# A change to a kernel

A Trainium2 kernel in raw Bass. Each change is traced through the code before it is run; then its result is given, and at the end why.

## The inputs

From the reference program:

~~~python
D_MODEL = 1024
BATCH = 1
SEQ = 1024
DEPTH = 1
CHUNK = 64
Q_BLOCK = 128
SGU_CHUNK = 128
HEAD_DIM = 64
D_ATTN = D_MODEL // 2
N_ATTN_HEADS = D_ATTN // HEAD_DIM
D_SGU = D_MODEL // 2
SGU_GROUP_DIM = 64
N_SGU_GROUPS = D_SGU // SGU_GROUP_DIM
D_MIX = D_ATTN + D_SGU
D_IN = 3 * D_ATTN + N_ATTN_HEADS + 2 * D_SGU
D_FF = -(-8 * D_MODEL // (3 * 256)) * 256
EPS = 1e-6
CTX_LEN = 256
GRID_W = 64
N_HEADS = 16
N_KV_HEADS = 4
GROUP = N_HEADS // N_KV_HEADS
HEAD_DIM_2 = D_MODEL // N_HEADS
ATTN_WIDTH = N_HEADS * HEAD_DIM_2
KV_WIDTH = N_KV_HEADS * HEAD_DIM_2
WINDOW = 128
ROPE_BASE = 10000.0
CONV_WIDTH = D_MODEL
CONV_SIZE = 3
N_EXPERTS = 16
EXPERT_FF = D_MODEL
CAPACITY_FACTOR = 2
N_MOD = 6
IN_WIDTH = ATTN_WIDTH + 2 * KV_WIDTH + 3 * CONV_WIDTH + 2 * D_MODEL
NEG_INF = -1e30
_drawn_inputs = setup_inputs
def setup_inputs(seed=0):
    out = dict(first_inputs(seed))
    for name, value in second_inputs(seed + 1).items():
        if name != "x":
            out[name + "_2"] = value
    return out
def setup_inputs(seed=0):
    import zlib
    import numpy as np
    out = dict(_drawn_inputs(seed))
    spreads = {}
    factors = {'sgu_ln_g': 4.874,
     'sgu_ln_b': 8.0,
     'ctx_2': 20.699,
     'b_mod_2': 3.038,
     'norm1_g_2': 7.39,
     'attn_sink_2': 8.0,
     'norm2_g_2': 51.621,
     'final_norm_g_2': 7.518,
     'c_ctx_2': 5.181,
     'w_proj_attn_2': 3.121}
    for name, (base, spread) in spreads.items():
        noise = np.random.default_rng([zlib.crc32(name.encode()), seed]).standard_normal(out[name].shape)
        drawn = base * np.exp(spread * noise) if base else spread * noise
        out[name] = jnp.asarray(drawn.astype(out[name].dtype))
    for name, factor in factors.items():
        out[name] = (out[name] * factor).astype(out[name].dtype)
    return out
~~~

## The kernel

This version passes the check below. Parts that the changes do not touch are left out, as marked.

~~~python
from contextlib import ExitStack
import numpy as np
import concourse.bass as bass
from concourse import mybir
F32 = mybir.dt.float32
F32R = mybir.dt.float32r
U32 = mybir.dt.uint32
ALU = mybir.AluOpType
ACT = mybir.ActivationFunctionType
AX = mybir.AxisListType
KB = 256
EPS = 1e-6
NEG = -1.0e30
NT = 8
SLAB = 204.25
AR0 = 48
SHARED = {
    "pe_once": "f_acc vec_turned kc_acc ws_turned sg_acc top_turned top_reversed tn_turned pc_acc",
    "act_once": "act_in kc_out_a ws_out_a sink_exp",
# ... lines 20 to 29 stand in the diff
    "high": "x_high at_high zu_high xn2_high h_high md_high tn_high o2_high y_high m2_high xe_high hb_high",
    "low": "x_low at_low zu_low xn2_low h_low o2_low y_low m2_low hb_low xe_low md_low tn_low",
    "s_acc": "s1_acc s2_acc", "s_max": "s1_max s2_max", "s_exp": "s1_exp s2_exp",
# ... lines 33 to 40 left out
    "load8": "cb_in0 e_raw9 wd_in0 xr_in0", "load9": "cb_in1 e_raw10 wd_in1 xr_in1",
    "load0": "x_in0 h_in0 q_in0", "load10": "cs_in ws_in wd_in2 k_in", "mod0": "mod_raw0 wd_in3 y_back0", "mod1": "mod_raw1 wd_in4 y_back1", "ln_dma": "ln_in wd_in5 grow_in",
# ... lines 43 to 48 stand in the diff
class Marks:
    def __init__(self, new_sem):
# ... lines 51 to 61 left out
    def then_inc(self, sem, by):
        return self
class Engine:
    def __init__(self, name, e, marks):
        self.name, self.e, self.marks, self.seen = name, e, marks, {}
        self.turn, self.freed, self.kept = 0, [None] * 8, ()
    def did(self, name, *key):
        return self._counted(name, key, 1)
    def landed(self, name, *key):
        return self._counted(name, key, 16)
# ... lines 72 to 78 left out
    def wait_ge(self, name, *key):
        m = self.marks
        if self.e is None:
            return
        value = m.value[(name, *key)] if key or name[-1] != "~" else m.counted(name)
        sem = m.sem(name)
        if self.seen.get(sem.name, 0) < value:
            self.e.wait_ge(sem, value)
            self.seen[sem.name] = value
# ... lines 88 to 94 left out
    def take(self, b, *freed_by):
        if self.freed[b]:
            self.wait_ge(*self.freed[b])
        self.freed[b] = freed_by
# ... lines 99 to 104 left out
    def tensor_tensor(self, o, a, b, op):
        return Unsent() if self.e is None else self.e.tensor_tensor(o, a, b, op)
# ... lines 107 to 136 left out
    def dma_start(self, o, i):
        return Unsent() if self.e is None else self.e.dma_start(o, i)
# ... lines 139 to 152 left out
def tile128(i):
    return slice(i * 128, (i + 1) * 128)
# ... lines 155 to 162 left out
):
    ctx = ExitStack()
    with ctx:
# ... lines 166 to 169 left out
        x1_dram, x2_dram, xh_dram, xa_dram, y_dram, sa_dram, sc_dram = (
            nc.dram_tensor(f"{n}_scratch", [1024, 1024], F32, kind="Internal").ap()
# ... lines 172 to 322 left out
        bank_of = {}
        def feat_group(pe, n, mt, h, rhs, sem, key, freed_by, ready=None):
            H, L = w_split(n)
            b = pe.bank(*freed_by)
            bank_of[(sem, *key)] = b
            pe.wait_ge("w_low", n)
            c = tile128(mt)
            for k in range(8):
                if ready:
                    pe.wait_ge(*ready(k))
# ... lines 333 to 345 left out
        def ps(sem, *key):
            return PS[:, bank_of.get((sem, *key), 0), :]
# ... lines 348 to 595 left out
        S1 = [[ar(80 + 8 * j + 4 * a, 1024) for a in range(2)] for j in range(2)]
# ... lines 597 to 796 left out
        x1 = ar(96, 8, 1024)
# ... lines 798 to 973 left out
        def merge_act(act):
            act.wait_ge("sg_out", 7)
            for i in range(NT):
# ... lines 977 to 979 left out
            for i in range(0, NT, 2):
# ... lines 981 to 983 left out
            for i in range(NT):
                act.wait_ge("zu_turned", i)
                act.activation(mz[0][:, :, tile128(i)], turned("zu_turned", i), ACT.Copy).then_inc(*act.did("zu_high", i))
            for c in range(2):
                w_high(act, W_O + c + 2)
                for i in range(NT):
                    if c and i >= 4:
                        xn_high(act, "B11", i - 4)
                        xn_high(act, "B21", i - 4)
# ... lines 993 to 998 stand in the diff
                        root_of(act, ssum[:, 0:4], "x1", 0)
                        gu_high(act, 0, "P1")
                        gu_high(act, 0, "P2")
        def x1_mean(dve, h):
            dve.wait_ge("act_junk~", "x1", 4 * h + 3, 1)
            sums4(dve, 4 * h, True)
            mean_of(dve, ssum[:, 4 * h:4 * h + 4], 1024, "x1", h)
        def merge_dve(dve):
# ... lines 1007 to 1017 left out
            for i in range(1, NT, 2):
# ... lines 1019 to 1021 left out
            for i in range(NT):
# ... lines 1023 to 1025 left out
            for c in range(2):
                w_low(dve, W_O + c + 2)
                for i in range(NT):
                    if c and i >= 4:
                        xn_low(dve, "B11", i - 4)
                        xn_low(dve, "B21", i - 4)
                        if i == 4:
                            gu_low(dve, 0, "P6")
                            gu_low(dve, 0, "P7")
                    xs = x1[:, i, half512(c)]
# ... lines 1036 to 1041 stand in the diff
                        for i_ in range(4):
                            xt1_scale(dve, i_)
                        gu_low(dve, 0, "P1")
                        gu_low(dve, 0, "P2")
        def merge_pool(pool):
            pool.wait_ge("zu_low", 7)
            pool.dma_start(x1, x[0].rearrange("(i p) n -> p i n", p=128)).then_inc(*pool.landed("x_again"))
            pool.dma_start(ffn_row, ffn_norm_g[0].partition_broadcast(128)).then_inc(*pool.landed("x_again"))
# ... lines 1050 to 1056 stand in the diff
        modr, modc = ar(96, 6, 128), ar(102, 2, 128)
        biasr, n1r, n2r = ar(99, 6, 128), ar(103, 128), ar(103.5, 128)
# ... lines 1059 to 1141 left out
        GU_ORDER = "P1 P6 P2 P7 P5 P4 P3".split()
        GU_B = {"P1": "B11", "P2": "B21", "P3": "B22", "P4": "T4", "P5": "T1", "P6": "T2", "P7": "T3"}
# ... lines 1144 to 1147 left out
        S_of = {S: ar(144 + 2 * n, 4, 128) for n, S in enumerate(("S1", "S2", "S3", "S4"))}
        ho = [ar(112, 1024), ar(116, 1024)]
        u2, u3 = ar(124, 512), ar(126, 512)
        def xn_source(T, i):
            a, b = half512(0), half512(1)
            return {"B11": x1[:, i, a], "B21": x1[:, i, b], "B22": x1[:, i + 4, b], "T1": x1[:, i, a],
                    "T3": x1[:, i + 4, a], "T2": t2[i], "T4": x1[:, i, b]}[T]
        def xn_ready(T, i):
            if T[0] == "B":
                return "xt1_scaled", i + 4 * (T == "B22")
            return ("xt1_diff_v", i) if T == "T1" else ("xt1_diff_p", T, i)
# ... lines 1159 to 1165 stand in the diff
            dve.wait_ge("xt1_scaled", i + 4)
            dve.wait_ge("xn2_turned", "B11", i)
            dve.tensor_tensor(x1[:, i, 0:512], x1[:, i + 4, 0:512], x1[:, i, 0:512], ALU.subtract).then_inc(*dve.did("xt1_diff_v", i))
        def xn_diff_pool(pool, T, i):
            a, b = half512(0), half512(1)
            pool.wait_ge("xt1_diff_v", i)
            if T == "T3":
                pool.tensor_tensor(x1[:, i + 4, a], x1[:, i + 4, b], x1[:, i + 4, a], ALU.subtract).then_inc(*pool.did("xt1_diff_p", T, i))
            elif T == "T2":
                pool.tensor_tensor(t2[i], x1[:, i + 4, b], x1[:, i, a], ALU.subtract).then_inc(*pool.did("xt1_diff_p", T, i))
            else:
                pool.wait_ge("xt1_diff_p", "T2", i)
                pool.wait_ge("xn2_turned", "B21", i)
                pool.tensor_tensor(x1[:, i, b], t2[i], x1[:, i, b], ALU.subtract).then_inc(*pool.did("xt1_diff_p", T, i))
# ... lines 1180 to 1201 left out
        def gu_high(act, c, P):
            if c == 22:
                return
            m = 7 * c + GU_ORDER.index(P)
            act.wait_ge(f"w_raw{(W_GU + c) % 2}", W_GU + c)
            if P in ("P6", "P7", "P5", "P3"):
                act.wait_ge("gu_sum", c, {"P6": "S2", "P7": "S3", "P5": "S1", "P3": "S4"}[P])
            if m < 8:
                act.wait_ge(*w_done.get(W_O + 2 + m // 4, ("w_low", 0)))
            else:
                act.wait_ge("gu_acc", (m - 8) // 7, GU_ORDER[(m - 8) % 7])
            act.activation(gu_split(c, P)[0], gu_source(c, P), ACT.Copy).then_inc(*act.did("w_high", W_GU + c, P))
        def gu_low(dve, c, P):
            if c == 22:
                return
            H, L = gu_split(c, P)
            dve.wait_ge("w_high", W_GU + c, P)
            dve.tensor_tensor(L, gu_source(c, P), H.bitcast(F32), ALU.subtract).then_inc(*dve.did("w_low", W_GU + c, P))
            if P == "P3":
                dve.named("w_low", W_GU + c)
        def gu_sums(pool, c):
# ... lines 1223 to 1227 left out
            for S, P, a, b, op in (("S1", "P5", a21, a22, ALU.add), ("S2", "P6", S_of["S1"], a11, ALU.subtract),
# ... lines 1229 to 1231 left out
                if S == "S2":
                    pool.wait_ge("gu_sum", c, "S1")
                if S == "S4":
                    pool.wait_ge("gu_sum", c, "S2")
                pool.tensor_tensor(S_of[S], a, b, op).then_inc(*pool.did("gu_sum", c, S))
        def gu_product(pe, c, P):
            H, L = gu_split(c, P)
            Bh, Bl = XN[GU_B[P]]
            if P == "P2":
                bank_of["gu_acc", c, P] = bank_of["gu_acc", c, "P1"]
                pe.wait_ge("gu_silu", c, "s1")
            elif P == "P3":
                bank_of["gu_acc", c, P] = bank_of["gu_acc", c, "P5"]
                pe.wait_ge("gu_up", c, "C22")
            else:
                bank_of["gu_acc", c, P] = pe.bank(*{"P1": ("gu_silu", c, 0), "P6": ("gu_up", c, "U2"), "P7": ("gu_up", c, "U3"),
                                                    "P5": ("gu_up", c, "C12"), "P4": ("gu_up", c, "C21")}[P])
            pe.wait_ge("w_low", W_GU + c, P)
            pe.wait_ge("xn2_low", GU_B[P], 3)
            for k in range(4):
                t = mm3(pe, ps("gu_acc", c, P), (H[:, k, :], L[:, k, :]), (Bh[:, k, :], Bl[:, k, :]),
                        k == 0 and P not in ("P2", "P3"), k == 3, **(dict(skip_group_check=True) if P in ("P2", "P3") else {}))
            t.then_inc(*pe.did("gu_acc", c, P))
            if c == 21 and P in ("P5", "P3"):
                w_done[W_GU + 20 + (P == "P3")] = ("gu_acc", c, P)
        def gu_s1(c):
            return ar(120, 512) if c else sil[1]
        def gu_first(act, c):
            act.wait_ge("gu_acc", c, "P1")
            if c:
                act.wait_ge("gu_up", c - 1, "U2")
            act.activation(gu_s1(c), ps("gu_acc", c, "P1"), ACT.Copy).then_inc(*act.did("gu_silu", c, "s1"))
        def gu_silu0(act, c):
            act.wait_ge("gu_acc", c, "P2")
            if c:
                act.wait_ge("h_out", c - 1, 0)
            act.activation(sil[0], ps("gu_acc", c, "P2"), ACT.Silu).then_inc(*act.did("gu_silu", c, 0))
# ... lines 1269 to 1271 left out
        def gu_u2(dve, c):
            dve.wait_ge("gu_silu", c, "s1")
            dve.wait_ge("gu_acc", c, "P6")
            dve.tensor_tensor(u2, ps("gu_acc", c, "P6"), gu_s1(c), ALU.add).then_inc(*dve.did("gu_up", c, "U2"))
        def gu_u3(dve, c):
            dve.wait_ge("gu_up", c, "U2")
            dve.wait_ge("gu_acc", c, "P7")
            dve.tensor_tensor(u3, ps("gu_acc", c, "P7"), u2, ALU.add).then_inc(*dve.did("gu_up", c, "U3"))
        def gu_c22(dve, c):
            dve.wait_ge("gu_up", c, "U3")
            dve.wait_ge("gu_acc", c, "P5")
            if c >= 2:
                dve.wait_ge(f"h_st{c % 2}", c - 2)
            dve.tensor_tensor(ho[c % 2][:, 512:1024], ps("gu_acc", c, "P5"), u3, ALU.add).then_inc(*dve.did("gu_up", c, "C22"))
        def gu_c21(dve, c):
            dve.wait_ge("gu_acc", c, "P4")
            dve.tensor_tensor(ho[c % 2][:, 0:512], u3, ps("gu_acc", c, "P4"), ALU.subtract).then_inc(*dve.did("gu_up", c, "C21"))
        def gu_c12(dve, c):
            dve.wait_ge("gu_acc", c, "P3")
            if c:
                dve.wait_ge("h_out", c - 1, 1)
            dve.tensor_tensor(sil[1], ps("gu_acc", c, "P3"), u2, ALU.add).then_inc(*dve.did("gu_up", c, "C12"))
        def gu_gated(pool, c):
            for h in range(2):
# ... lines 1296 to 1298 left out
                pool.tensor_tensor(v, v, sil[h], ALU.mult).then_inc(*pool.did("h_out", c, h))
            pool.wait_ge("h_out", c, 1)
# ... lines 1301 to 1326 left out
        t_all, s_all = ar(64, 11, 512), ar(112, 11, 512)
# ... lines 1328 to 1330 left out
        CHUNKS = [(0, 4), (4, 4), (8, 3)]
# ... lines 1332 to 1339 left out
        H_AT = {(P, t): j for j, (P, t, b) in enumerate(H_RING)}
        W_AT = {(P, t): j for j, (P, t, b) in enumerate(W_RING)}
        def dn_step(P, t):
            return 11 * DN_ORDER.index(P) + t
        def h_block(b, t0, nt):
            r0 = 128 * (t0 + 11 * (b[2] == "2"))
            return h_dram[r0:r0 + 128 * nt, half512(int(b[1]) - 1)]
        def w_block(b, t0, nt):
            r0 = 128 * (t0 + 11 * (b[1] == "2"))
            return w_down[0][r0:r0 + 128 * nt, half512(int(b[2]) - 1)]
        def blocks(v):
            return v.rearrange("(t p) n -> p t n", p=128)
        def h_ring_load(sp, j):
# ... lines 1353 to 1357 left out
            sp.dma_start(h_slot[s_], h_block(b, t, 1)).then_inc(*sp.landed(f"h_in{s_}", "d", j))
        def w_ring_load(sp, j):
            (P, t, b), s_ = W_RING[j], ring_slot(j)
            if ring_before(j) is not None:
                P_, t_, _ = W_RING[ring_before(j)]
                sp.wait_ge("h_low", dn_step(P_, t_), "B")
                if P_ == "P1":
                    sp.wait_ge("x2_half", "T1", t_ // 4)
            sp.dma_start(w_slot[s_], w_block(b, t, 1)).then_inc(*sp.landed(f"wd_in{s_}", "d", j))
        def rest_load(sp):
            sp.wait_ge("gu_acc", 21, "P3")
            sp.dma_start(h_rest, h_block("A11", 8, 3).rearrange("(t p) n -> p t n", p=128)).then_inc(*sp.landed("rest_in"))
            sp.dma_start(w_rest, w_block("B22", 8, 3).rearrange("(t p) n -> p t n", p=128)).then_inc(*sp.landed("rest_in"))
        ASIDE = [("S1", 0), ("S1", 1), ("S1", 2), ("S3", 0), ("S2", 0), ("S2", 1), ("S2", 2), ("T3", 0),
# ... lines 1372 to 1376 left out
        def aside_load(sp, S, c):
            n, (t0, m) = ASIDE.index((S, c)), CHUNKS[c]
            if n >= 2:
                sp.wait_ge("x2_half", *ASIDE[n - 2])
            if n == 1:
                sp.wait_ge("w_low", W_GU + 20)
            src = w_block("B12", t0, m) if S == "T3" else h_block({"S1": "A22", "S2": "A11", "S3": "A21"}[S], t0, m)
            sp.dma_start(places_aside[n % 2][:, 0:m, :], blocks(src)).then_inc(*sp.landed(f"aside{n % 2}", S, c))
# ... lines 1385 to 1391 left out
        def w_last_load(sp, t):
# ... lines 1393 to 1396 left out
            sp.dma_start(w_slot[t % 4], w_block("B22", t, 1)).then_inc(*sp.landed(f"wd_in{t % 4}", "last", t))
        def ffn_sp(sp):
# ... lines 1399 to 1407 left out
            sp.wait_ge("rows_st")
            sp.wait_ge("w_low", W_GU + 21)
# ... lines 1410 to 1418 stand in the diff
            sp.wait_ge("gu_acc", 21, "P4")
# ... lines 1420 to 1430 stand in the diff
                    if h_free(j) == n:
                        h_ring_load(sp, j)
# ... lines 1433 to 1436 left out
                if n == SUM_AT["T3", 2]:
                    sp.wait_ge("x2_half", "T3", 2)
# ... lines 1439 to 1442 left out
            w_load(sp, W_V2)
            for t in range(4, 11):
# ... lines 1445 to 1456 stand in the diff
            pe.kept += (bank_of["gu_acc", 0, "P7"],)
            for i in range(4):
                turn_xn(pe, "T4", i)
# ... lines 1460 to 1469 stand in the diff
        def dn_bank(P, i):
            return i + 4 * (P in ("P5", "P3"))
        def down_pe(pe):
            for P in DN_ORDER:
                added = P in ("P2", "P3")
                for t in range(11):
# ... lines 1476 to 1478 left out
                    for i in range(4):
                        b = dn_bank(P, i)
                        if t == 0:
                            pe.take(b, *(("dn_s1", i) if P == "P1" else ("x2_half", DN_TAKEN[P], i)))
# ... lines 1483 to 1490 left out
        def ffn_act(act):
            gu_high(act, 0, "P5")
            root_of(act, ssum[:, 4:8], "x1", 1)
            for P in "P4 P3".split():
                gu_high(act, 0, P)
            gu_first(act, 0)
            gu_silu0(act, 0)
            for T in "T1 B22 T3 T2 T4".split():
# ... lines 1499 to 1501 left out
            act.activation(cc[:, 0, :], vcol(V_C), ACT.Silu).then_inc(*act.did("act_in", "silu_c0"))
            act.activation(cc[:, 1, :], vcol(V_CC), ACT.Silu).then_inc(*act.did("act_in", "silu_c"))
# ... lines 1504 to 1510 stand in the diff
                for P in "P2 P7 P5 P4 P3".split():
                    gu_high(act, c + 1, P)
# ... lines 1513 to 1518 left out
        def added(S, t):
            c = t // 4
            if S in ("T2", "T4", "S4"):
                return f"dn_add_{S[0]}{'0bc'[c]}", S, c
            return "x2_half", S, c
        def dn_source(n, x):
            P, t = DN_ORDER[n // 11], n % 11
            if x == "A":
                if P in ("P5", "P6", "P3"):
                    return s_all[:, t, :], added({"P5": "S1", "P6": "S2", "P3": "S4"}[P], t)
# ... lines 1529 to 1540 left out
        def dn_highs(act, n):
            for x, ring in (("A", hs), ("B", ws)):
                v, ready = dn_source(n, x)
                act.wait_ge(*ready)
                if n >= 4:
                    act.wait_ge("dn_acc", n - 4, 3)
                else:
                    act.wait_ge("gu_acc", 21, "P1" if x == "A" else "P2")
# ... lines 1549 to 1552 left out
        def dn_lows(dve, n):
            for x, ring in (("A", hs), ("B", ws)):
                H, L = ring[n % 4]
                dve.wait_ge("h_high", n, x)
                if x == "B" and n >= 66:
                    dve.scalar_tensor_tensor(L, dn_source(n, x)[0], -1.0, H.bitcast(F32), ALU.mult, ALU.subtract).then_inc(
                        *dve.did("h_low", n, x))
                else:
                    dve.tensor_tensor(L, dn_source(n, x)[0], H.bitcast(F32), ALU.subtract).then_inc(*dve.did("h_low", n, x))
        def ring_rows(at_, P, ring, sem, c):
            t0, m = CHUNKS[c]
            js = [at_[P, t0 + a] for a in range(m)]
            return ring(ring_slot(js[0]), m), [(f"{sem}{ring_slot(j)}", "d", j) for j in js]
        def dn_sum(dve, S, c):
            t0, m = CHUNKS[c]
            sv, tv, aside = s_all[:, t0:t0 + m, :], t_all[:, t0:t0 + m, :], None
            if S != "T1":
                aside = places_aside[ASIDE.index((S, c)) % 2][:, 0:m, :]
# ... lines 1571 to 1577 stand in the diff
                out_, a, b, op, ready = sv, aside, sv, ALU.subtract, [("h_low", dn_step("P5", t0 + m - 1), "A")]
            elif c == 2:
                v, ready = h_rest if S == "S3" else w_rest, [("rest_in",)]
                out_, a, b, op = v, v, aside, ALU.subtract
            else:
                v, ready = ring_rows(H_AT, "P7", h_ring, "h_in", c) if S == "S3" else ring_rows(W_AT, "P7", w_ring, "wd_in", c)
                out_, a, b, op = v, v, aside, ALU.subtract
            for event in ready:
                dve.wait_ge(*event)
            if S != "T1":
                dve.wait_ge(f"aside{ASIDE.index((S, c)) % 2}", S, c)
            dve.tensor_tensor(out_, a, b, op).then_inc(*dve.did("x2_half", S, c))
        def dn_negate(act, c):
            t0, m = CHUNKS[c]
            v = t_all[:, t0:t0 + m, :]
            act.wait_ge("h_low", dn_step("P6", t0 + m - 1), "B")
# ... lines 1594 to 1598 left out
        def dn_squares(act, c, tiles):
            for i in tiles:
                q = SQ_ORDER.index((c, i))
                act.wait_ge("x2_half", SQ_READY[c, i // 4 * 4], i % 4)
# ... lines 1603 to 1634 left out
        def ffn_dve(dve):
            x1_mean(dve, 1)
            gu_low(dve, 0, "P5")
            inverse_of(dve, ssum[:, 4:8], rs8[:, 4:8], "x1", 1)
# ... lines 1639 to 1641 left out
            for P in "P4 P3".split():
                gu_low(dve, 0, P)
            for i in range(4):
                xn_low(dve, "T1", i)
            for T in "B22 T3 T2 T4".split():
                for i in range(4):
                    xn_low(dve, T, i)
            gu_u2(dve, 0)
# ... lines 1650 to 1657 stand in the diff
            for c in range(1, 22):
                qs = mod_at(c)
                gu_u2(dve, c)
                for P in "P1 P6 P2".split():
                    gu_low(dve, c + 1, P)
# ... lines 1663 to 1665 left out
                for P in "P7 P5".split():
                    gu_low(dve, c + 1, P)
                gu_c22(dve, c)
                gu_low(dve, c + 1, "P4")
                for q in qs[1:-2]:
                    mod_add(dve, q)
                if c == 21:
# ... lines 1673 to 1685 stand in the diff
                if c == 19:
                    rows_dve(dve)
# ... lines 1688 to 1705 left out
        def dn_result(dve, what):
            for i in range(4):
                if what == "C11":
                    dve.wait_ge("dn_acc", dn_step("P2", 10), i)
                    dve.wait_ge("x1_back", "first")
                    xs = x2[:, i, half512(0)]
                    dve.tensor_tensor(xs, PS[:, i, :], xs, ALU.add).then_inc(*dve.did("x2_half", "C11", i))
                elif what == "U2":
                    dve.wait_ge("dn_acc", dn_step("P6", 10), i)
                    dve.wait_ge("dn_s1", i)
                    dve.tensor_tensor(dU2[:, i, :], dU2[:, i, :], PS[:, i, :], ALU.subtract).then_inc(*dve.did("x2_half", "U2", i))
                elif what == "U2_in":
                    dve.wait_ge("x2_half", "U2", i)
                    dve.wait_ge("x1_back", "second")
                    xs = x2[:, i, half512(1)]
                    dve.tensor_tensor(xs, xs, dU2[:, i, :], ALU.add).then_inc(*dve.did("x2_half", "U2_in", i))
                elif what == "U3":
                    dve.wait_ge("dn_acc", dn_step("P7", 10), i)
                    dve.wait_ge("x2_half", "U2", i)
                    dve.tensor_tensor(dU3[:, i, :], PS[:, i, :], dU2[:, i, :], ALU.add).then_inc(*dve.did("x2_half", "U3", i))
                elif what == "U3_in":
                    dve.wait_ge("x2_half", "U3", i)
                    dve.wait_ge("x1_back", "last")
                    xs = x2[:, i + 4, half512(1)]
                    dve.tensor_tensor(xs, xs, dU3[:, i, :], ALU.add).then_inc(*dve.did("x2_half", "U3_in", i))
                elif what == "U3_in0":
                    dve.wait_ge("x2_half", "U3", i)
                    dve.wait_ge("x1_back", "last")
                    xs = x2[:, i + 4, half512(0)]
                    dve.tensor_tensor(xs, xs, dU3[:, i, :], ALU.add).then_inc(*dve.did("x2_half", "U3_in0", i))
                elif what == "C22":
                    dve.wait_ge("x2_half", "U3_in", i)
                    xs = x2[:, i + 4, half512(1)]
                    dve.wait_ge("dn_acc", dn_step("P5", 10), i)
                    dve.tensor_tensor(xs, xs, PS[:, i + 4, :], ALU.subtract).then_inc(*dve.did("x2_half", "C22", i))
                elif what == "C21":
                    dve.wait_ge("x2_half", "U3_in0", i)
                    xs = x2[:, i + 4, half512(0)]
                    dve.wait_ge("dn_acc", dn_step("P4", 10), i)
                    dve.tensor_tensor(xs, PS[:, i, :], xs, ALU.add).then_inc(*dve.did("x2_half", "C21", i))
                else:
                    dve.wait_ge("x2_half", "U2_in", i)
                    xs = x2[:, i, half512(1)]
                    dve.wait_ge("dn_acc", 76, i)
                    dve.tensor_tensor(xs, xs, PS[:, i + 4, :], ALU.subtract).then_inc(*dve.did("x2_half", "C12", i))
        def down_dve(dve):
            sums = {n: what for what, n in SUM_AT.items()}
# ... lines 1753 to 1762 stand in the diff
                if n == 37:
                    dve.wait_ge("act_junk~", "cx", 1, 1)
# ... lines 1765 to 1792 left out
                    modulate_dve(dve, n // 2 - 32)
        def row_load(pool, dst, j, c, sem):
# ... lines 1795 to 1800 stand in the diff
            for c in range(22):
                gu_sums(pool, c + 1)
# ... lines 1803 to 1806 left out
                    rows_pool_in(pool)
                if c == 20:
# ... lines 1809 to 1815 stand in the diff
            t0, m = CHUNKS[c]
            if S == "T2":
                pool.wait_ge("h_low", dn_step("P5", t0 + m - 1), "B")
                v, src = t_all[:, t0:t0 + m, :], w_block("B22", t0, m)
            elif S == "T4":
                pool.wait_ge("dn_neg", "T4", c)
                v, src = t_all[:, t0:t0 + m, :], w_block("B21", t0, m)
            else:
                pool.wait_ge("h_low", dn_step("P6", t0 + m - 1), "A")
                v, src = s_all[:, t0:t0 + m, :], h_block("A12", t0, m)
            event = added(S, t0)
            pool.dma_add(v, blocks(src)).then_inc(*pool.landed(*event))
        def down_pool(pool):
            pool.wait_ge("h_low", 12, "B")
            pool.dma_start(x2[:, 0:4, 0:512], x1_dram[0:512, 0:512].rearrange("(i p) n -> p i n", p=128)).then_inc(
# ... lines 1831 to 1840 left out
            pool.dma_start(x2[:, 0:4, 512:1024], x1_dram[0:512, 512:1024].rearrange("(i p) n -> p i n", p=128)).then_inc(
# ... lines 1842 to 1847 left out
            pool.dma_start(x2[:, 4:8, :], x1_dram[512:1024, :].rearrange("(i p) n -> p i n", p=128)).then_inc(
                *pool.landed("x1_back", "last"))
            pool.wait_ge("x2_half", "U3", 3)
            pool.dma_start(sqB, rows_dram[1, 2560:3072].partition_broadcast(128)).then_inc(*pool.landed("sqrow_b"))
# ... lines 1852 to 1872 left out
        def x2_store(pool, i):
            pool.wait_ge("x2_half", *(("C21", i - 4) if i >= 4 else ("C12", i)))
# ... lines 1875 to 1881 left out
        def modulate_pool(pool, i):
            pool.wait_ge("xt2_scaled", i)
            pool.tensor_tensor(x2[:, i, :], x2[:, i, :], sh1row, ALU.add).then_inc(*pool.did("xt2", i))
# ... lines 1885 to 1891 left out
        def md_high(act, what, i, k0):
            act.wait_ge("md_turned", what, i, k0)
            if what == "c":
                act.wait_ge("x2_half", "C21", 3)
# ... lines 1896 to 1911 left out
        def tn_diff_dve(dve, i):
            dve.wait_ge("xt2", i)
            dve.wait_ge("xt2", i + 4)
            dve.wait_ge("md_turned", "x", i, 0)
            dve.tensor_tensor(x2[:, i, 0:512], x2[:, i + 4, 0:512], x2[:, i, 0:512], ALU.subtract).then_inc(*dve.did("tn_diff_v", i))
        def tn_diff_pool(pool, T, i):
            a, b = half512(0), half512(1)
            pool.wait_ge("tn_diff_v", i)
            if T == "T3":
                pool.wait_ge("md_turned", "x", i + 4, 0)
                pool.tensor_tensor(x2[:, i + 4, a], x2[:, i + 4, b], x2[:, i + 4, a], ALU.subtract).then_inc(*pool.did("tn_diff_p", T, i))
            elif T == "T2":
                pool.wait_ge("h_low", 76, "B")
                pool.tensor_tensor(tb[i], x2[:, i + 4, b], x2[:, i, a], ALU.subtract).then_inc(*pool.did("tn_diff_p", T, i))
            else:
                pool.wait_ge("tn_diff_p", "T2", i)
                pool.wait_ge("tn_turned", "T2", i)
                pool.tensor_tensor(tb[i], tb[i], x2[:, i, b], ALU.subtract).then_inc(*pool.did("tn_diff_p", T, i))
# ... lines 1930 to 1932 left out
        def tn_high(act, T, i):
            act.wait_ge("tn_turned", T, i)
            if T == "T2":
                act.wait_ge("tn_turned", "T3", 3)
                act.wait_ge("tn_diff_p", "T2", 3)
            if T == "T4":
                act.wait_ge("tn_turned", "T1", 3)
                act.wait_ge("tn_diff_p", "T4", 3)
# ... lines 1941 to 1979 left out
        def md_turn(pe, i):
            pe.wait_ge("xt2", i)
# ... lines 1982 to 2005 left out
        def st_sum(c):
# ... lines 2007 to 2014 left out
        def st_sums(e, c):
# ... lines 2016 to 2022 left out
            for S, P, a, b, op in (("S1", "P5", a21, a22, ALU.add), ("S2", "P6", SB["S1"], a11, ALU.subtract),
# ... lines 2024 to 2026 left out
                if S == "S2":
                    e.wait_ge(st_sum(c), c, "S1")
                if S == "S4":
                    e.wait_ge(st_sum(c), c, "S2")
                e.tensor_tensor(SB[S], a, b, op).then_inc(*e.did(st_sum(c), c, S))
        def st_high(act, c, P):
# ... lines 2033 to 2035 left out
            if P in ST_SUM:
                act.wait_ge(st_sum(c), c, ST_SUM[P])
# ... lines 2038 to 2084 left out
        def st_dst_free(e, c, q):
# ... lines 2086 to 2112 left out
            elif j:
                e.wait_ge("zmul", j - 1, half)
# ... lines 2115 to 2171 left out
        def zb_gate(pool, m, h):
# ... lines 2173 to 2176 left out
            pool.tensor_tensor(v, v, ub[h], ALU.mult).then_inc(*pool.did("zmul", m, h))
        def conv_taps(dve, m, step):
            y = yb[m % 2]
            w0, w1, w2_ = (vecT[:, V_CW + 8 * s_ + m:V_CW + 8 * s_ + m + 1] for s_ in range(3))
            if step == 0:
                dve.wait_ge("zmul", m, 0)
                dve.wait_ge("zmul", m, 1)
# ... lines 2184 to 2187 left out
                else:
                    dve.wait_ge("g_st0", 3)
                    dve.wait_ge("g_st1", 3)
# ... lines 2191 to 2213 left out
        def residual_load(sp, i):
            if i == 0:
                sp.wait_ge("o2_acc", 15)
                sp.dma_start(growb, final_norm_g.partition_broadcast(128)).then_inc(*sp.landed("grow_in"))
# ... lines 2218 to 2228 left out
        def second_sp(sp):
            w_load(sp, W_ST)
            w_load(sp, W_ST + 1)
            for i in range(NT):
                sp.wait_ge("xt2", i)
# ... lines 2234 to 2239 left out
            sp.wait_ge("zmul", 7, 1)
# ... lines 2241 to 2245 left out
            sp.wait_ge("st_acc", LAST, "P6")
# ... lines 2247 to 2366 left out
        def second_dve(dve):
# ... lines 2368 to 2425 left out
            for c in range(1, NST):
                kind, j = ST[c]
                if c == C_AT["b", 0]:
                    dve.wait_ge("g_st2", 3)
                    dve.wait_ge("g_st3", 3)
# ... lines 2431 to 2461 left out
                if c == LAST:
                    y_low(dve, 0, 0)
# ... lines 2464 to 2469 stand in the diff
                x2_store(pool, i)
            for i in (7, 0, 1, 2, 3):
# ... lines 2472 to 2475 left out
            for T in "T2 T4".split():
# ... lines 2477 to 2499 left out
        sinkr, esk = sm(16), sm(16)
# ... lines 2501 to 2503 left out
        on = sil
        q2t = ar(0, 8, 8, 128)
        yl_raw = [ar(76, 8, 512), ar(92, 8, 512)]
        yl_of = [rr(76, 8, 512), rr(92, 8, 512)]
# ... lines 2508 to 2517 left out
        def y_load(sp, h):
            if h == 0:
                sp.wait_ge("y_st1", 7)
            sp.dma_start(yl_raw[h], y_dram[:, half512(h)].rearrange("(k p) n -> p k n", p=128)).then_inc(*sp.landed(f"y_back{h}"))
        def yh_of(h, k):
            return yh[8 * h + k]
        def y_high(act, h, k):
# ... lines 2525 to 2530 left out
            else:
# ... lines 2532 to 2541 stand in the diff
            i, pr, j = s // 8, s // 4 % 2, s % 4
            return i, pr, j, (8 * pr + j, 8 * pr + 4 + j)
        def keys2(i):
            return ["c0", "c1"] + list(range(max(0, i - 1), min(NT, i + 2)))
# ... lines 2546 to 2569 left out
        def qk2(pe, s):
# ... lines 2571 to 2575 left out
            k0, k1 = max(0, i - 1), min(NT, i + 2)
# ... lines 2577 to 2584 left out
            t.then_inc(*pe.did("s2_acc", s))
# ... lines 2586 to 2609 left out
        def sums2(pe, g):
            b = 4 + pe.turn % 2
            pe.turn += 1
            pe.take(b, "o2_out", g)
            bank_of["o2_sums", g] = b
# ... lines 2615 to 2618 left out
        def fill_part(pe, p, k1):
            n, k = p // 4, 2 * (p % 4) + k1
            w, h = W_PC + n // 2, n % 2
            H, L = w_split(w)
# ... lines 2623 to 2629 stand in the diff
                w_done[w] = ("pc_acc", n)
        def mix_pe(pe):
            pe.wait_ge("k_in")
            pe.wait_ge(*v2_out(4))
# ... lines 2634 to 2652 stand in the diff
                    sums2(pe, s // 4 - 1)
            values2(pe, 15)
            sums2(pe, 15)
            pe.turn = 0
        def p2_evacuate(e, s, c):
# ... lines 2658 to 2664 left out
            p = PS[:, bank_of.get(("p2_turned", s, c), 4), 0:512 if c < 2 else 256].rearrange("p (k n) -> p k n", n=128)
# ... lines 2666 to 2701 left out
        def max2(dve, s):
            i, pr, j, heads = step2(s)
            n = 128 * len(keys2(i))
            for a in range(2):
                h = heads[a]
                m1 = mx[:, (2 * s + a) % 32:(2 * s + a) % 32 + 1]
                dve.wait_ge("s2_acc", s)
# ... lines 2709 to 2714 left out
                dve.tensor_scalar(nms[:, i % 2, h:h + 1], m1, sinkr[:, h:h + 1], -1.0, ALU.max, ALU.mult).then_inc(
                    *dve.did("s2_shift", s, a))
        def row_sums2(dve, g):
            i, hs = g // 2, slice(8 * (g % 2), 8 * (g % 2) + 8)
            dve.wait_ge("s2_exp", 4 * g + 3, 1)
            dve.tensor_tensor(esk[:, hs], sinkr[:, hs], nms[:, i % 2, hs], ALU.add).then_inc(*dve.did("sink_arg", g))
# ... lines 2721 to 2737 left out
        def mix_dve(dve):
            dve.wait_ge("amask")
            dve.wait_ge("sink_in")
            max2(dve, 0)
            y_low(dve, 0, 2)
            y_low(dve, 0, 3)
            for s in range(NS2):
                if s >= 12 and s % 8 == 4:
                    w_low(dve, W_PC + s // 8 + 1)
                if s + 1 < NS2:
                    max2(dve, s + 1)
# ... lines 2749 to 2755 stand in the diff
                    o2_normed(dve, s // 4 - 1)
                if s % 4 == 3:
                    pc_take(dve, s // 4)
        def mix_masks(pool):
# ... lines 2760 to 2765 left out
                               pattern=[[1, 128]], channel_multiplier=-1).then_inc(*pool.did("amask", 0))
            pool.affine_select(out=amask[:, 512:640], in_=amask[:, 512:640], compare_op=ALU.is_ge, fill=NEG, base=0,
# ... lines 2768 to 2776 stand in the diff
                    pool.wait_ge("o2_rinv", g)
                    if g:
# ... lines 2779 to 2839 left out
        def proj_dve(dve):
            for h in range(2):
                if h:
                    w_low(dve, W_PA + 1)
                for k in range(8):
                    if h == 0 and k == 2:
                        dve.wait_ge("o2_acc", 15)
                        dve.wait_ge("s2_acc", 63)
# ... lines 2848 to 2872 left out
        def proj_pool(pool):
            pool.wait_ge("o2_sums", 15)
            pool.wait_ge("rows_st")
            for dst, c in ((g1row, 2), (g2row, 5), (A2row, 4), (sh2row, 3)):
                src = rows_dram[0:1, 1024 * c:1024 * c + 1024]
                pool.dma_start(dst, src.partition_broadcast(128).rearrange("p a n -> p (a n)")).then_inc(*pool.landed("grows_in"))
# ... lines 2879 to 2942 left out
        def out2_pe(pe):
# ... lines 2944 to 2950 left out
            for what, *part in ROUTE:
# ... lines 2952 to 2966 left out
                elif what == "route":
                    k0, k1 = part
# ... lines 2969 to 2978 left out
                elif what == "pair":
# ... lines 2980 to 2984 left out
                    pe.transpose(PS[0:32, bank_of["aff_turned",], tile128(i)], aff2[:, i, :], ident).then_inc(*pe.did("aff_turned", i))
# ... lines 2986 to 3089 left out
                    pool.tensor_tensor(v, v, sh2row, ALU.add).then_inc(*pool.did("hx2_last"))
# ... lines 3091 to 3526 left out
def kernel(**inputs):
# ... lines 3528 to 3534 left out
    for name in _INS + ["cos", "sin"]:
        a = _np.ascontiguousarray(cos if name == "cos" else sin if name == "sin" else inputs[name])
        arrays[f"in_{name}_dram"] = a
        args.append(nc.dram_tensor(f"in_{name}_dram", a.shape, _mybir.dt.from_np(a.dtype), kind="ExternalInput").ap())
    for i, (shape, dtype) in enumerate(_OUTS):
        dt = _mybir.dt.from_np(_np.dtype(dtype))
        args.append(nc.dram_tensor(f"out_{i}_dram", shape, dt, kind="ExternalOutput").ap())
# ... lines 3542 to 3545 left out
~~~

## The check

Each version is built for the chip and then run in the instruction-level simulator with its race detector on. The run must end, and the outputs must be finite and agree with the reference within bounds. A version can fail by a data race, a semaphore race, a deadlock, NaN or inf, wrong values, a read of memory that it has not written, or a refusal by the build. The simulator fills memory that was never written with NaN and refuses most reads of bytes that still belong to an earlier tile. The race detector takes semaphore waits and drains, with what follows from them, as order. Queue order serves between TensorE's matmuls and transposes, except in the row-tile case below; on another engine it does not order a compute instruction's write after an earlier compute instruction's read, whatever the distance. It also counts as data races, when nothing orders them, two engines on one PSUM bank and 32-partition quadrant, reads included; two matmuls from different row tiles of one tiling mode into one bank and quadrant; and two Pool instructions in which different Q7 cores both read or both write the same 16 partitions, the cores being counted from each operand's start partition. A wait on an engine's compute instruction covers its earlier compute instructions. Most reads of SBUF or PSUM bytes last written under another tensor's name are refused, padding included.

## Change 1, to the kernel above

~~~diff
--- before.py
+++ after.py
@@ -20,10 +20,10 @@
     "dve_once": "setup_bs setup_vec gate gate_c kc_out_v ws_masked ws_out_v zb_clear rows_sum rows_gain "
                 "st_sum_v softmax lg_raw lg_shifted lc_out wr_gain sh2_spread a2_cols top top_idf top_taken chosen idx_out "
                 "cx_scaled cx_shifted xt2_scaled x2_last",
-    "pool_once": "xt2 gu_sum h_out hx2_last st_sum zmul tn_diff_p",
+    "pool_once": "xt2 gu_sum h_out hx2_last st_sum zmul tn_diff_p y_low_p",
     "rows_dma": "rows_in xrows_in", "grow_dma": "sqrow_a crows_in", "sqrow_dma": "sqrow_b", "x1_dma": "x1_back cx_in",
     "mod_st00": "mod_st00 x2s0", "mod_st01": "mod_st01 x2s1", "mod_st10": "mod_st10 x2s2", "mod_st11": "mod_st11 x2s3",
-    "g_st0": "x2s4 g_st0", "g_st1": "x2s5 g_st1", "g_st2": "x2s6 g_st2", "g_st3": "x2s7 g_st3",
+    "g_st0": "x1s4 x2s4 g_st0", "g_st1": "x1s5 x2s5 g_st1", "g_st2": "x1s6 x2s6 g_st2", "g_st3": "x1s7 x2s7 g_st3",
     "scaled_a": "at_scaled_a zu_scaled_a",
     "scaled_v": "x_scaled at_scaled_v zu_scaled_v xt1_scaled xt1_diff_v",
     "scaled_p": "at_scaled_p xt1_diff_p",
@@ -43,6 +43,7 @@
     "xast0": "xa_st0 dn_add_T0 rope_st0", "xast1": "xa_st1 dn_add_Tb rope_st1", "xast2": "xa_st2 dn_add_Tc rope_st2",
     "xhst0": "xh_st0 dn_add_S0 x2n_st0", "xhst1": "xh_st1 dn_add_Sb x2n_st1", "xhst2": "xh_st2 dn_add_Sc",
     "w_raw0": "w_raw0 rest_in", "w_raw1": "w_raw1 aside1", "x_dma": "wd_in6", "y_dma": "wd_in7", "st0": "y_st0 h_st0 pc_st0", "st1": "y_st1 h_st1 pc_st1",
+    "gl0": "gl0 ct_in1", "gl1": "gl1 ct_in2",
     "x_row_sums": "x1_half x2_half", "rope_step": "rope_swap rope_cos rope_sin",
 }
 SEM_OF = {event: sem for sem, events in SHARED.items() for event in events.split()}
@@ -993,6 +994,8 @@
                         if i == 4:
                             gu_high(act, 0, "P6")
                             gu_high(act, 0, "P7")
+                        if i == 7:
+                            gu_high(act, 1, "P1")
                     act.wait_ge("x1_half", c, i)
                     square(act, x1[:, i, half512(c)], ssq[:, i, c:c + 1], "x1", i, c)
                     if (c, i) == (1, 3):
@@ -1036,6 +1039,8 @@
                     dve.wait_ge("wo_acc", c, 1, i)
                     dve.wait_ge("x_again")
                     dve.tensor_tensor(xs, PS[:, i, :], xs, ALU.add).then_inc(*dve.did("x1_half", c, i))
+                    if (c, i) == (1, 7):
+                        gu_low(dve, 1, "P1")
                     if (c, i) == (1, 3):
                         x1_mean(dve, 0)
                         inverse_of(dve, ssum[:, 0:4], rs8[:, 0:4], "x1", 0)
@@ -1050,7 +1055,8 @@
             gu_sums(pool, 0)
             for i in range(NT):
                 pool.wait_ge("x1_half", 1, i)
-                pool.dma_start(x1_dram[tile128(i), :], x1[:, i, :]).then_inc(*pool.landed(f"x1_st{i // 4}"))
+                pool.dma_start(x1_dram[tile128(i), :], x1[:, i, :]).then_inc(
+                    *pool.landed(f"x1s{i}" if i >= 4 else "x1_st0"))
         cc = sm(2, 8)
         accs = [[ar(96, 512), ar(98, 512)], [ar(100, 512), ar(102, 512)]]
         mraw = [ar(104, 2, 512), ar(108, 2, 512)]
@@ -1159,7 +1165,7 @@
         def xt1_scale(dve, i):
             dve.wait_ge("rstd", "x1", i // 4)
             dve.wait_ge("x_again")
-            dve.wait_ge(f"x1_st{i // 4}")
+            dve.wait_ge(f"x1s{i}" if i >= 4 else "x1_st0")
             dve.scalar_tensor_tensor(x1[:, i, :], x1[:, i, :], rs8[:, i:i + 1], ffn_row, ALU.mult, ALU.mult).then_inc(
                 *dve.did("xt1_scaled", i))
         def xn_diff_dve(dve, i):
@@ -1410,9 +1416,11 @@
             for t in range(8):
                 h_ring_load(sp, t)
                 w_ring_load(sp, t)
+        CT_IN = "ct_in ct_in1 ct_in2".split()
         def down_sp(sp):
             sp.wait_ge("gu_acc", 21, "P7")
-            sp.dma_start(t_all, blocks(w_block("B12", 0, 11))).then_inc(*sp.landed("ct_in"))
+            for c, (t0, m) in enumerate(CHUNKS):
+                sp.dma_start(t_all[:, t0:t0 + m, :], blocks(w_block("B12", t0, m))).then_inc(*sp.landed(CT_IN[c]))
             for j in range(8, 10):
                 h_ring_load(sp, j)
                 w_ring_load(sp, j)
@@ -1420,11 +1428,14 @@
             sp.wait_ge("gu_up", 21, "C12")
             sp.wait_ge("h_st0", 20)
             sp.wait_ge("h_st1", 21)
-            sp.dma_start(s_all, blocks(h_block("A21", 0, 11))).then_inc(*sp.landed("aside0"))
             for n in range(66):
                 for k in range(12):
                     if aside_free(k) == n:
-                        aside_load(sp, *ASIDE[k])
+                        S, c = ASIDE[k]
+                        if S == "S1":
+                            t0, m = CHUNKS[c]
+                            sp.dma_start(s_all[:, t0:t0 + m, :], blocks(h_block("A21", t0, m))).then_inc(*sp.landed(f"aside{k % 2}"))
+                        aside_load(sp, S, c)
                 for j in range(10, 44):
                     if in_rest(j):
                         continue
@@ -1445,12 +1456,14 @@
                 w_last_load(sp, t)
         def ffn_pe(pe):
             gu_product(pe, 0, "P1")
+            gu_product(pe, 1, "P1")
+            pe.kept = early = (bank_of["gu_acc", 1, "P1"],)
             gu_product(pe, 0, "P2")
             for T in "T1 B22 T3".split():
                 for i in range(4):
                     turn_xn(pe, T, i)
             gu_product(pe, 0, "P5")
-            pe.kept = (bank_of["gu_acc", 0, "P5"],)
+            pe.kept += (bank_of["gu_acc", 0, "P5"],)
             for i in range(4):
                 turn_xn(pe, "T2", i)
             gu_product(pe, 0, "P7")
@@ -1460,10 +1473,11 @@
             for P in "P6 P4".split():
                 gu_product(pe, 0, P)
             gu_product(pe, 0, "P3")
-            pe.kept = ()
+            pe.kept = early
             for c in range(1, 22):
-                for P in GU_ORDER:
+                for P in GU_ORDER[c == 1:]:
                     gu_product(pe, c, P)
+                    pe.kept = ()
                 for m in mod_done(c - 1):
                     mod_sum_pe(pe, m)
         DN_TAKEN = {"P1": "dn_s1", "P2": "C11", "P5": "C22", "P6": "U2", "P7": "U3", "P4": "C21", "P3": "C12"}
@@ -1504,7 +1518,8 @@
             for c in range(22):
                 if c:
                     gu_first(act, c)
-                gu_high(act, c + 1, "P1")
+                if c:
+                    gu_high(act, c + 1, "P1")
                 gu_high(act, c + 1, "P6")
                 if c:
                     gu_silu0(act, c)
@@ -1571,7 +1586,7 @@
             if S == "T1":
                 v, ready = ring_rows(W_AT, "P1", w_ring, "wd_in", c)
                 out_, a, b, op = tv, v, tv, ALU.subtract
-                ready.append(("ct_in",))
+                ready.append((CT_IN[c],))
             elif S == "S1":
                 out_, a, b, op, ready = sv, sv, aside, ALU.add, []
             elif S == "S2":
@@ -1650,8 +1665,7 @@
             gu_u3(dve, 0)
             gu_c22(dve, 0)
             gu_c21(dve, 0)
-            for P in "P1 P6".split():
-                gu_low(dve, 1, P)
+            gu_low(dve, 1, "P6")
             gu_c12(dve, 0)
             for P in "P2 P7 P5 P4 P3".split():
                 gu_low(dve, 1, P)
@@ -1673,13 +1687,12 @@
                     dn_lows(dve, 0)
                     dn_lows(dve, 1)
                 gu_c21(dve, c)
-                if c == 21:
-                    dn_lows(dve, 2)
                 gu_low(dve, c + 1, "P3")
                 for q in qs[2:-1]:
                     mod_add(dve, q)
                 gu_c12(dve, c)
                 if c == 21:
+                    dn_lows(dve, 2)
                     dn_lows(dve, 3)
                 for q in qs[-1:]:
                     mod_add(dve, q)
@@ -1753,10 +1766,10 @@
             results = {24: "C11", 46: "U2", 48: "U2_in", 57: "U3", 58: "U3_in", 59: "C22", 62: "U3_in0", 68: "C21"}
             for n in range(4, 77):
                 dn_lows(dve, n)
+                if n in results:
+                    dn_result(dve, results[n])
                 if n in sums:
                     dn_sum(dve, *sums[n])
-                if n in results:
-                    dn_result(dve, results[n])
                 if n in (27, 29):
                     h2_sum(dve, 0, n - 27)
                     h2_sum(dve, 0, n - 26)
@@ -1795,6 +1808,7 @@
             src = rows_dram[j:j + 1, 1024 * c:1024 * c + 1024]
             pool.dma_start(dst, src.partition_broadcast(128).rearrange("p a n -> p (a n)")).then_inc(*pool.landed(sem))
         def ffn_pool(pool):
+            pool.wait_ge("xt1_diff_v", 3)
             for T in "T3 T2 T4".split():
                 for i in range(4):
                     xn_diff_pool(pool, T, i)
@@ -1809,7 +1823,8 @@
                     rows_pool_out(pool)
             pool.wait_ge("gu_acc", 21, "P3")
             pool.wait_ge("x1_st0")
-            pool.wait_ge("x1_st1")
+            for i in range(4, NT):
+                pool.wait_ge(f"x1s{i}")
             pool.wait_ge("h_out", 21, 1)
             pool.dma_start(sqA, rows_dram[1, 2048:2560].partition_broadcast(128)).then_inc(*pool.landed("sqrow_a"))
         def dn_add(pool, S, c):
@@ -2464,6 +2479,7 @@
                     y_low(dve, 0, 1)
                 st_c12(dve, c)
         def second_pool(pool):
+            pool.dma_start(sinkr, attn_sink_2[0].rearrange("a b -> (a b)").partition_broadcast(128)).then_inc(*pool.landed("sink_in"))
             for i in (4, 5, 6):
                 modulate_pool(pool, i)
             for i in range(4):
@@ -2532,10 +2548,12 @@
                 for x in range(4):
                     act.wait_ge(f"g_st{x}", 7)
             act.activation(yh_of(h, k), yl_raw[h][:, k, :], ACT.Copy).then_inc(*act.did("y_high", h, k))
-        def y_low(dve, h, k):
-            dve.wait_ge("y_high", h, k)
-            dve.tensor_tensor(yl_of[h][:, k, :], yl_raw[h][:, k, :], yh_of(h, k).bitcast(F32), ALU.subtract).then_inc(
-                *dve.did("y_low", h, k))
+        def y_low_of(h):
+            return "y_low_p" if h else "y_low"
+        def y_low(e, h, k):
+            e.wait_ge("y_high", h, k)
+            e.tensor_tensor(yl_of[h][:, k, :], yl_raw[h][:, k, :], yh_of(h, k).bitcast(F32), ALU.subtract).then_inc(
+                *e.did(y_low_of(h), h, k))
         def y_parts(s):
             return [(n // 8, n % 8) for n in (2 * s + 4, 2 * s + 5)] if s < 6 else []
         def step2(s):
@@ -2623,7 +2641,7 @@
             if k == 0:
                 pe.take(6, "pc_out", n)
             pe.wait_ge("w_low", w)
-            pe.wait_ge("y_low", h, k)
+            pe.wait_ge(y_low_of(h), h, k)
             t = mm3(pe, PS[:, 6, :], (H[:, k, :], L[:, k, :]), (yh_of(h, k), yl_of[h][:, k, :]), k == 0, k == 7)
             if k == 7:
                 t.then_inc(*pe.did("pc_acc", n))
@@ -2634,19 +2652,21 @@
             pe.wait_ge(*v2_out(5))
             pe.wait_ge("kc_out_a")
             pe.wait_ge("kc_out_v")
-            for b in range(4, 8):
-                pe.take(b, "s2_acc", 0)
             qk2(pe, 0)
             for s in range(NS2):
                 j = s % 4
+                if s == 0:
+                    for k1 in range(2):
+                        fill_part(pe, 0, k1)
                 if s + 1 < NS2:
                     qk2(pe, s + 1)
                 if s and j == 0:
                     values2(pe, s // 4 - 1)
-                fill_part(pe, s, 0)
                 turn2(pe, s, 0)
                 turn2(pe, s, 1)
-                fill_part(pe, s, 1)
+                if s:
+                    for k1 in range(2):
+                        fill_part(pe, s, k1)
                 if len(chunks2(s)) == 3:
                     turn2(pe, s, 2)
                 if s > 4 and j == 1:
@@ -2749,7 +2769,8 @@
                 p2_evacuate(dve, s, 1)
                 p2_evacuate(dve, s, 2)
                 for h, k in y_parts(s):
-                    y_low(dve, h, k)
+                    if h == 0:
+                        y_low(dve, h, k)
                 if s % 4 == 3:
                     row_sums2(dve, s // 4)
                 if s > 4 and s % 4 == 1:
@@ -2768,9 +2789,11 @@
                                pattern=[[-1, 128]], channel_multiplier=1).then_inc(*pool.did("amask", 1))
             pool.affine_select(out=amask0[:, 384:512], in_=amask0[:, 384:512], compare_op=ALU.is_ge, fill=NEG, base=0,
                                pattern=[[-1, 128]], channel_multiplier=1).then_inc(*pool.did("amask", 2))
-            pool.dma_start(sinkr, attn_sink_2[0].rearrange("a b -> (a b)").partition_broadcast(128)).then_inc(*pool.landed("sink_in"))
         def mix_pool(pool):
             for s in range(NS2):
+                for h, k in y_parts(s):
+                    if h:
+                        y_low(pool, h, k)
                 if s % 4 == 3:
                     g = s // 4
                     hs = slice(8 * (g % 2), 8 * (g % 2) + 8)
~~~

### Trace

1. The hunks in order.
- Event table: `y_low_p` joins `pool_once`. `x1s4`..`x1s7` join the `g_st0`..`g_st3` semaphores. `ct_in1` and `ct_in2` share with `gl0` and `gl1`.
- `merge_act` and `merge_dve`: the high and low split of weight chunk 1, "P1", moves up to (c,i)=(1,7).
- `merge_pool`, `xt1_scale`, `ffn_pool`: one semaphore per x1 store for tiles 4..7.
- `down_sp`: `t_all` is loaded in three chunks under `CT_IN`. `s_all` is loaded in chunks inside the loop, counted on `aside{k % 2}`.
- `ffn_pe`: `gu_product(pe, 1, "P1")` goes early, with its PSUM bank in `pe.kept`.
- `ffn_act` and `ffn_dve`: the old chunk-1 "P1" calls are removed. `dn_lows(dve, 2)` moves after `gu_c12`.
- `down_dve`: results come before sums. `ffn_pool`: a wait on `xt1_diff_v` 3 is added.
- `sinkr` load moves to the start of `second_pool`.
- `y_low` for h=1 goes to Pool as `y_low_p`.
- `mix_pe`: the takes of banks 4..7 are dropped and fills regrouped.

2. Early chunk-1 "P1": is its destination free? `m = 7 * c + GU_ORDER.index(P)` is 7, so `gu_high` waits `w_done` of W_O+3, as at its old place. The raw weights are covered by the `w_raw` wait. VectorE does the low part after `x1_half` (1,7), which needs the last W_O product but nothing from ScalarE's square of tile 7. When SP loads chunk 1 is on left-out lines. On the printed lines no cycle appears.

3. Are there doubles or gaps in "P1"? ScalarE skips c=0 through `if c:`, and VectorE's loop became `gu_low(dve, 1, "P6")`. Chunk 1 is split once, and chunks 2..21 still come from c=1..20. PE runs `GU_ORDER[c == 1:]`, so P1 of chunk 1 is multiplied once.

4. Could another group destroy the PSUM bank of chunk-1 P1 before P2 adds to it? `pe.kept = early` holds it, and `+=` adds the P5 and P7 banks of chunk 0. After `pe.kept = early`, P6 of chunk 1 allocates while the bank is still kept. Then `pe.kept = ()`, and the next product is P2, which reuses the bank without allocating. The Trainium skill's PSUM page says a `first_mm` clears bits over the whole bank, and no other group opens there in between.

5. x1 stores. For i=4 VectorE waits `x1s4`, for i=7 `x1s7`, each a full 16 of its own DMA. Pool waits all four before later work, so x2 stores on the same semaphores follow them. Tiles 0..3 keep `x1_st0` at 64.

6. `t_all` chunks are (0,4), (4,4), (8,3), eleven in all. `dn_sum` "T1" of chunk c waits `CT_IN[c]`. Three distinct semaphores serve three DMAs, and the later uses of `gl0` and `gl1` are left out.

7. `s_all` chunks. Before, one load added 16 to `aside0` ahead of the loop. Now, for k=0,1,2 (ASIDE starts S1 0, S1 1, S1 2), an `s_all` DMA is issued and then `aside_load`.
- k=0: `aside0` gets 16 from `s_all` chunk 0 and 16 from A22 chunk 0. VectorE waits for 32 beyond the base.
- k=1: `aside1`, which shares `w_raw1`, gets 16 + 16. Can these meet the old wait for the last gate/up weights? SP has already waited `gu_up` 21 "C12", which follows all of chunk 21.
- k=2: `aside0` again.

8. Is the k=2 increment ordered after VectorE's wait for k=0? The guard is inside `aside_load`: `if n >= 2:` then `sp.wait_ge("x2_half", *ASIDE[n - 2])`, that is `x2_half` S1 0. The new line runs first: `sp.dma_start(s_all[:, t0:t0 + m, :], ...).then_inc(*sp.landed(f"aside{k % 2}"))`, then `aside_load(sp, S, c)`. So the third `aside0` DMA is issued without that guard. VectorE's wait in `dn_sum` S1 0 is for base+32. With chunk 0's `s_all` landed (16), increments of the k=2 `s_all` DMA can supply what A22 chunk 0 should. The Trainium skill's DMA page warns of exactly this: two DMAs in flight on one semaphore let a wait pass before the earlier one has landed.

9. Does another SP wait close it? In each n the aside loop comes before the ring loads, so only waits from earlier n count. The ring loads wait on `h_low` of a step, and `w_ring_load` on `x2_half` T1. VectorE runs `dn_lows(dve, n)` before `dn_sum` of that n, so an `h_low` wait for the step of S1 0's sum does not cover the sum; only a later step's would. A T1 wait would cover it only if that T1 sum came after S1 0. `aside_free`, `SUM_AT`, and `h_free` are left out, so an incidental cover cannot be excluded. The explicit `x2_half` guard in `aside_load` is the printed order, and the new DMA sits ahead of it.

10. Bytes of the k=2 load: `s_all` rows 8..10 lie at ar(128)..ar(134), and the waits on C12 and both `h_st` still precede it. The data itself is safe; the count is the issue.

11. `down_dve` swap: at n=24 C11 waits step 21, whose lows are issued; at n=46 U2 waits step 43, at 57 U3 waits 54. None needs the sum of the same n.

12. `y_low` on Pool: the operands are SBUF, so legal for GpSimd. Pool does k 0,1 at s=2, then 2,3 at s=3, then may block on `o2_rinv` 0. PE needs k 0,1 at s=4 and k 2,3 at s=5, followed by `sums2(pe, 0)`. Pool then does k 4..7 for PE's s=6 and 7. No cycle shows.

13. `mix_pe`: the dropped takes leave each user of banks 4..7 to wait for its own. `fill_part` takes 6 and `sums2` takes 4 or 5; the users in `turn2` and `values2` are left out. The `sinkr` load moves earlier into an `sm` buffer whose allocation rule is left out.

14. Weighing: the one place where a printed order is lost is `aside0` at k=2, an increment issued before the wait on the sum that consumes the earlier count. Unless a hidden ring wait happens to cover it, the detector should report a wait that different increments can meet. The forecast is a semaphore race on `aside0`, with moderate confidence because of the left-out schedule.

Verdict before the run: it fails with a semaphore race (chance of passing: 42 in 100).

### Result

The version failed with a semaphore race.

~~~text
SemaphoreRace: DVE (I-8176) waits for semaphore $241 s_aside0 >= 32, which can be met by SP (I-539) (incremented it to 16), SP (I-540) (incremented it to 32) and also by SP (I-540) (incremented it to 32), SP (I-570) (incremented it to 48): on hardware the wait may pass after either.
~~~

## Trying a fix

Step 8 found this: likely I-539 and I-540 are chunk 0's `s_all` and A22 loads, and I-570 the `s_all` load at k=2, raising `s_aside0` from 32 to 48 unguarded. The repair must put the wait on `x2_half` of `ASIDE[k - 2]` before that load too.

~~~diff
--- before.py
+++ after.py
@@ -1434,4 +1434,6 @@
                         S, c = ASIDE[k]
                         if S == "S1":
+                            if k >= 2:
+                                sp.wait_ge("x2_half", *ASIDE[k - 2])
                             t0, m = CHUNKS[c]
                             sp.dma_start(s_all[:, t0:t0 + m, :], blocks(h_block("A21", t0, m))).then_inc(*sp.landed(f"aside{k % 2}"))
~~~

The S1 sum of chunk 0 follows VectorE's wait for 32, so the increment to 48 is now ordered after that wait. `aside_load` already waits for the same sum right after this load, so no new deadlock arises. On `aside1`, the `gu_up` wait already orders the k=1 load. The remaining risk is a hidden fault in the dropped bank takes or the early `sinkr` load, whose surroundings are left out. Chance of passing: 73 in 100.

The patched version passed the check.

The run confirms that the added `x2_half` wait closes the reported race, and that no other fault shows in the simulator; the patched version was not run on a chip. The patch cures the fault. It gives up only the early start of the `s_all` load at k=2, which now waits for the S1 chunk 0 sum. The dropped bank takes and the early `sinkr` load passed with the rest, not alone.

## Why change 1 failed

Where a wait counts DMAs' increments, an increment that it did not count is safe only if it is ordered after the wait, or after the increments that the wait counted. Issue order on SP gives neither: it does not order the load after VectorE's wait, and the packets of a DMA may be spread over several DMA engines, with nothing ordered across those. The Trainium skill's DMA page adds that stale data from such sharing was seen on trn2 in one test program. A chip would be exposed; this kernel was not run there.

Before the change, `s_all` was one DMA ahead of the loop, and the next increment of `aside0` after the k=0 load came behind the guard in `aside_load`.

The trace in hindsight. Step 8 decided it, and its order of lines holds. Its example lets the k=2 load stand in for A22 chunk 0; the message prints the other case, where that load, which takes the count to 48, stands in for chunk 0's `s_all` load, which takes it to 16.

Step 9's doubt, whether a ring wait happens to cover the S1 chunk 0 sum, is settled: none did.

Step 11 rested on the left-out `DN_ORDER`, step 4 on the left-out method `bank`, and steps 2, 6, 12 and 13 on other left-out lines. The patched version passes with those parts unchanged, in the simulator only. The trace named no second fault, and none showed.

To carry over. When one DMA is split into pieces, or a load is added, on a semaphore that other loads share, check each new increment against every wait that does not count it: it must be ordered after that wait, or after the increments that the wait counted. A guard inside a helper called after the new load does not order that load.
